# A change to a kernel

A Trainium2 kernel in Tile. Each change is traced through the code before it is run; then its result is given, and at the end why.

## The inputs

From the reference program:

~~~python
D_MODEL = 2048
BATCH = 1
SEQ = 256
DEPTH = 1
DEC_BATCH = 1
DEC_SEQ = 32
PAST_LEN = 512
CHUNK = 64
D_POOL = 1024
POOL_WINDOWS = (2, 4, 8, 16)
N_POOL_GROUPS = 4
POOL_GROUP = D_POOL // N_POOL_GROUPS
POOL_HIST = max(POOL_WINDOWS) - 1
D_SSD = 2048
SSD_HEAD_DIM = 64
SSD_HEADS = D_SSD // SSD_HEAD_DIM
SSD_GROUPS = 2
HEADS_PER_GROUP = SSD_HEADS // SSD_GROUPS
D_STATE = 128
SSD_CONV = 4
CONV_DIM = D_SSD + 2 * SSD_GROUPS * D_STATE
D_MIX = D_POOL + D_SSD
D_IN_PROJ = D_POOL + D_SSD + CONV_DIM + SSD_HEADS
D_FF = 5632
FFN_CONV = 3
EPS = 1e-6
kernel_name = "pool_ssd_hybrid_streaming_step"
_drawn_inputs = setup_inputs
def setup_inputs(seed: int = 0) -> dict:
    key = jax.random.key(seed)
    ks = jax.random.split(key, 32)
    f32 = jnp.float32
    nrm = lambda k, shape, sc: jax.random.normal(k, shape, f32) * sc
    gain = lambda k, shape: 1.0 + 0.1 * jax.random.normal(k, shape, f32)
    dt0 = jnp.exp(jax.random.uniform(ks[10], (DEPTH, SSD_HEADS), f32, np.log(1e-3), np.log(1e-1)))
    return {
        "x_prompt": nrm(ks[0], (BATCH, SEQ, D_MODEL), 1.0),
        "x_sample": nrm(ks[1], (DEC_BATCH, DEC_SEQ, D_MODEL), 1.0),
        "cache_pool": nrm(ks[2], (DEPTH, DEC_BATCH, POOL_HIST, D_POOL), 1.0),
        "state_ssd_conv": nrm(ks[3], (DEPTH, DEC_BATCH, SSD_CONV - 1, CONV_DIM), 1.0),
        "state_ssd": nrm(ks[4], (DEPTH, DEC_BATCH, SSD_HEADS, SSD_HEAD_DIM, D_STATE), 0.1),
        "state_ffn_conv": nrm(ks[5], (DEPTH, DEC_BATCH, FFN_CONV - 1, 2 * D_FF), 1.0),
        "norm_mix_pre": gain(ks[6], (DEPTH, D_MODEL)),
        "w_in": nrm(ks[7], (DEPTH, D_MODEL, D_IN_PROJ), D_MODEL ** -0.5),
        "w_pool": nrm(ks[8], (DEPTH, N_POOL_GROUPS, POOL_GROUP, POOL_GROUP), POOL_GROUP ** -0.5),
        "pool_scale": gain(ks[9], (DEPTH, D_POOL)),
        "ssd_conv_w": nrm(ks[11], (DEPTH, SSD_CONV, CONV_DIM), SSD_CONV ** -0.5),
        "ssd_conv_b": nrm(ks[12], (DEPTH, CONV_DIM), 0.02),
        "ssd_dt_bias": dt0 + jnp.log(-jnp.expm1(-dt0)),
        "ssd_a_log": jnp.log(jax.random.uniform(ks[13], (DEPTH, SSD_HEADS), f32, 1.0, 16.0)),
        "ssd_d": gain(ks[14], (DEPTH, SSD_HEADS)),
        "ssd_norm": gain(ks[15], (DEPTH, D_SSD)),
        "w_out": nrm(ks[16], (DEPTH, D_MIX, D_MODEL), D_MIX ** -0.5),
        "norm_mix_post": gain(ks[17], (DEPTH, D_MODEL)),
        "norm_ffn_pre": gain(ks[18], (DEPTH, D_MODEL)),
        "w_up": nrm(ks[19], (DEPTH, D_MODEL, 2 * D_FF), D_MODEL ** -0.5),
        "ffn_conv_w": nrm(ks[20], (DEPTH, FFN_CONV, 2 * D_FF), FFN_CONV ** -0.5),
        "ffn_conv_b": nrm(ks[21], (DEPTH, 2 * D_FF), 0.02),
        "w_down": nrm(ks[22], (DEPTH, D_FF, D_MODEL), D_FF ** -0.5),
        "norm_ffn_post": gain(ks[23], (DEPTH, D_MODEL)),
    }
def setup_inputs(seed=0):
    import zlib
    import numpy as np
    out = dict(_drawn_inputs(seed))
    spreads = {}
    factors = {'ffn_conv_b': 3.462}
    for name, (base, spread) in spreads.items():
        noise = np.random.default_rng([zlib.crc32(name.encode()), seed]).standard_normal(out[name].shape)
        drawn = base * np.exp(spread * noise) if base else spread * noise
        out[name] = __import__('jax').numpy.asarray(drawn.astype(out[name].dtype))
    for name, factor in factors.items():
        out[name] = (out[name] * factor).astype(out[name].dtype)
    return out
~~~

## The kernel

This version passes the check below. Parts that the changes do not touch are left out, as marked.

~~~python
from contextlib import ExitStack
import concourse.bass as bass
import concourse.tile as tile
from concourse import mybir
from concourse._compat import with_exitstack
from concourse.masks import make_identity
F32 = mybir.dt.float32
F32R = mybir.dt.float32r
AF = mybir.ActivationFunctionType
ALU = mybir.AluOpType
AX = mybir.AxisListType
PSUM = bass.MemoryType.PSUM
DRAM = bass.MemoryType.DRAM
P = 128
TC = {"schedule_with_timeline_sim": True}
D_MODEL = 2048
NP_ = 256
NS = 32
NT = NP_ + NS
D_POOL = 1024
D_SSD = 2048
CONV = 2560
HEADS = 32
D_FF = 5632
EPS = 1e-6
KD = D_MODEL // P
NX = D_SSD // P
NF = D_FF // P
NXC = CONV // P
NU = D_POOL // P
BLK = ((0, P), (P, P), (NP_, NS))
WINDOWS = (2, 4, 8, 16)
HALF = NF // 2
MW = 416
EVAC = 100
FIRST = ((0, 1), (1, 1), (2, 1), (3, 1), (4, 2), (6, 2), (8, 2), (10, 3), (13, 3))
STORES = {3: 0, 9: 4, 15: 10}
BUSY = (7, 5)
PARAMETERS = 6
XS_RATE = (0, 0, 1, 0, 1, 0, 1, 0)
Z_RATE = (1, 0, 1, 1, 0, 1, 1, 0)
TAIL = NT - P
@with_exitstack
def body(
    ctx: ExitStack,
    tc: tile.TileContext,
    x_prompt,
    x_sample,
    cache_pool,
    state_ssd_conv,
    state_ssd,
    state_ffn_conv,
    norm_mix_pre,
    w_in,
    w_pool,
    pool_scale,
    ssd_conv_w,
    ssd_conv_b,
    ssd_dt_bias,
    ssd_a_log,
    ssd_d,
    ssd_norm,
    w_out,
    norm_mix_post,
    norm_ffn_pre,
    w_up,
    ffn_conv_w,
    ffn_conv_b,
    w_down,
    norm_ffn_post,
    y_prompt,
    y_sample,
    new_pool_p,
    new_pool_s,
    new_sconv_p,
# ... lines 76 to 80 left out
):
    nc = tc.nc
    act, dve, pool, pe, sp = nc.scalar, nc.vector, nc.gpsimd, nc.tensor, nc.sync
    def rows(ap):
        return ap.rearrange("o (t p) -> (o t) p", p=P)
    def rows3(ap):
        return ap.rearrange("o r (t p) -> (o r t) p", p=P)
    def rows4(ap):
        return ap.rearrange("o b r (t p) -> (o b r t) p", p=P)
    const = ctx.enter_context(tc.tile_pool(name="const", bufs=1))
    wpool = ctx.enter_context(tc.tile_pool(name="wpool", bufs=4))
    apool = ctx.enter_context(tc.tile_pool(name="apool", bufs=16))
    bpool = ctx.enter_context(tc.tile_pool(name="bpool", bufs=20))
    acc_ps = ctx.enter_context(tc.tile_pool(name="acc_ps", bufs=5, space=PSUM))
    aux_ps = ctx.enter_context(tc.tile_pool(name="aux_ps", bufs=3, space=PSUM))
    dram = ctx.enter_context(tc.tile_pool(name="dram", bufs=1, space=DRAM))
    def aux(shape, name):
        return aux_ps.tile(shape, F32, tag="aux", name=name)
    def atile(name):
        return apool.tile([P, 2, NT], F32R, tag="a", name=name)
    def btile(name):
        return bpool.tile([P, NT], F32, tag="b", name=name)
    def split_from(a, src, scale=None):
        if scale is None:
            act.activation(a[:, 0, :], src, AF.Copy)
            dve.tensor_tensor(a[:, 1, :], src, a[:, 0, :].bitcast(F32), op=ALU.subtract)
        else:
            return (
                act.activation(a[:, 0, :], src, AF.Copy, scale=scale),
                dve.scalar_tensor_tensor(
                    a[:, 1, :], src, scale, a[:, 0, :].bitcast(F32), op0=ALU.mult, op1=ALU.subtract
                ),
            )
    ahead = [0]
    def fetch_w(view, kb, nk, c0, nc_, pin=False):
        raw = wpool.tile([P, nk, nc_], F32, tag="raw", name="raw")
        with tc.high_priority(offset=ahead[0]):
            ins = sp.dma_start(out=raw, in_=view[:, kb : kb + nk, c0 : c0 + nc_])
            if pin:
                tc.keep_in_program_order(ins)
        return raw
    def split_w(raw, kb, nk, nc_, after=(), pin=False):
        out = []
        step = min(nk, 1024 // nc_)
        for k in range(0, nk, step):
            n = min(step, nk - k)
            hi = wpool.tile([P, n, nc_], F32R, tag="hi", name="whi")
            lo = wpool.tile([P, n, nc_], F32R, tag="lo", name="wlo")
            with ExitStack() as order:
                order.enter_context(tc.high_priority(offset=ahead[0]))
                for ins in after:
                    order.enter_context(tc.issue_after(ins.ins))
                parts = (
                    act.activation(hi, raw[:, k : k + n, :], AF.Copy),
                    dve.tensor_tensor(lo, raw[:, k : k + n, :], hi.bitcast(F32), op=ALU.subtract),
                )
                if pin:
                    for ins in parts:
                        tc.keep_in_program_order(ins)
            out.append([(kb + k + i, hi[:, i, :], lo[:, i, :]) for i in range(n)])
        return out
    def split_narrow(raw, kb, nk, nc_, pin):
        pin = tc.keep_in_program_order if pin else lambda ins: ins
        both = xin.tile([P, nk, 2, nc_], F32R, tag="both", bufs=2, name="both")
        pin(act.activation(both[:, :, 0, :], raw, AF.Copy))
        pin(dve.tensor_tensor(both[:, :, 1, :], raw, both[:, :, 0, :].bitcast(F32), op=ALU.subtract))
        return [(kb + k, both[:, k, :, :].rearrange("p r c -> p (r c)")) for k in range(nk)]
    def mm3(out, wh, wl, a, start, stop):
        pe.matmul(out, wh, a[:, 0, :], start=start, stop=False)
        pe.matmul(out, wh, a[:, 1, :], start=False, stop=False)
        pe.matmul(out, wl, a[:, 0, :], start=False, stop=stop)
    def project(view, groups, acts, ksplit, before=None, done=None, spare=(), hold=(), behind=None):
        n_all = sum(-(-w // P) for _, w in groups)
        accs = [acc_ps.tile([P, NT], F32, tag="acc", name="acc") for m in range(n_all - len(spare))]
        accs.extend(spare)
        k_first, k_last = ksplit[0][0], ksplit[-1][0] + ksplit[-1][1] - 1
        after = before(*ksplit[0]) if before else None
        for i, (kb, n) in enumerate(ksplit):
            raws = [fetch_w(view, kb, n, c0, w) for c0, w in groups]
            nxt = None
            if before and i + 1 < len(ksplit):
                nxt = before(*ksplit[i + 1])
            m0 = 0
            for raw, (c0, w) in zip(raws, groups):
                parts = split_w(raw, kb, n, w, ((after or ()) if m0 else ()) + (hold if i else ()))
                for q, part in enumerate(parts):
                    for m in range(w // P):
                        c = slice(m * P, (m + 1) * P)
                        with ExitStack() as order:
                            if behind and part[-1][0] == k_last and m0 + m + 1 == n_all:
                                order.enter_context(tc.issue_after(behind[-1].ins))
                            for k, hi, lo in part:
                                mm3(accs[m0 + m], hi[:, c], lo[:, c], acts[k], k == k_first, k == k_last)
                        if done and i + 1 == len(ksplit) and q + 1 == len(parts):
                            done(m0 + m, accs[m0 + m])
                m0 += w // P
            after = nxt
        return accs
    def blocks_out(d, t, src, pool_):
        s = pool_.tile([P, NT], F32, tag="blocks", bufs=1, name="blocks")
        dve.transpose(s, src)
        dv = d[:, t * P : (t + 1) * P].rearrange("(j r) (i f) -> i r j f", r=32, f=32)
        for i in range(4):
            sp.dma_start(out=dv[i], in_=s[32 * i : 32 * (i + 1), :].rearrange("r (j f) -> r j f", f=32))
    K16 = [(0, 8), (8, 8)]
    ident = const.tile([P, P], F32, name="ident")
    make_identity(nc, ident)
    ones = const.tile([P, P], F32, name="ones")
    pool.memset(ones, 1.0)
    tri = const.tile([P, P], F32, name="tri")
# ... lines 191 to 194 left out
    xin = start.enter_context(tc.tile_pool(name="xin", bufs=1))
    busy = xin.tile([P, NT], F32R, name="busy")
    for o, n in BLK:
        tc.keep_in_program_order(dve.tensor_copy(busy[:, o : o + n], ones[:, 0:n]))
    xs_ = xin.tile([P, D_MODEL], F32, name="xs_")
    tc.keep_in_program_order(dve.memset(xs_[: P - NS, : 2 * P], 0.0))
    eps_t = const.tile([P, 1], F32, name="eps_t")
    pool.memset(eps_t, EPS)
    warm = const.tile([P, 1], F32, name="warm")
    rec = const.tile([P, 16], F32, name="rec")
    for t in range(16):
        pool.memset(rec[:, t : t + 1], 1.0 / (t + 1))
    scan_one = const.tile([HEADS, NT], F32, name="scan_one")
# ... lines 208 to 211 left out
    NE = 4
    ebuf = []
    for i in range(NE):
        e = const.tile([P, 326], F32, name=f"ebuf{i}")
        pool.memset(e, 0.0)
        ebuf.append(e)
    g0_in = xin.tile([KD, P], F32, name="g0_in")
    act.dma_start(out=g0_in, in_=rows(norm_mix_pre))
    pb_in = xin.tile([108, P], F32, name="pb_in")
# ... lines 221 to 224 left out
    xt = xin.tile([P, 2, D_MODEL], F32, name="xt")
    tc.keep_in_program_order(act.dma_start(out=xs_[P - NS :, : 2 * P], in_=x_sample[0][:, : 2 * P]))
    tc.keep_in_program_order(act.activation(warm, eps_t, AF.Copy))
    busy_ps = aux([P, NT], "busy_ps")
    def keep_busy(n):
        for _ in range(n):
            tc.keep_in_program_order(pe.matmul(busy_ps, busy[:, 0:P], busy, start=True, stop=True))
    xpv = x_prompt.rearrange("o (b p) d -> p (o b) d", p=P)
    pa_in = xin.tile([124, P], F32, name="pa_in")
# ... lines 234 to 237 left out
    pc_in = xin.tile([120, P], F32, name="pc_in")
    pool.dma_start(out=pc_in, in_=rows4(cache_pool))
    hp = const.tile([HEADS, 3], F32, name="hp")
    for i, v in enumerate((ssd_dt_bias, ssd_a_log, ssd_d)):
        pool.dma_start(out=hp[:, i : i + 1], in_=v.rearrange("o h -> h o"))
    pf_in = xin.tile([NF * 2, 6, P], F32, name="pf_in")
# ... lines 244 to 248 left out
    def columns(src, n, name):
        o = const.tile([P, n], F32, name=name)
        p_ = aux([P, n], "pt")
        pe.transpose(p_, src, ident[:n, :n])
        dve.tensor_copy(o, p_)
        return o
    keep_busy(BUSY[0])
    g_mix_pre = columns(g0_in, KD, "g0")
    xn = []
    xT = xin.tile([P, KD, NT], F32, name="xT")
    xT_d = dram.tile([P, KD, NT], F32, name="xT_d")
    def input_load(kb, n):
        c = slice(kb * P, (kb + n) * P)
        tc.keep_in_program_order(sp.dma_start(out=xt[:, :, c], in_=xpv[:, :, c]))
    def input_tile(t):
        p_ = aux([P, NT], "pt")
        c = slice(t * P, (t + 1) * P)
        pin = tc.keep_in_program_order if t < 4 else lambda ins: ins
        pin(pe.transpose(p_[:, 0:P], xt[:, 0, c], ident))
        pin(pe.transpose(p_[:, P:NP_], xt[:, 1, c], ident))
        pin(pe.matmul(p_[:, NP_:NT], xs_[:, c], ident[:, P - NS :], start=True, stop=True))
        a = atile("xn")
        xn.append(a)
        def split():
            pin(act.activation(a[:, 0, :], p_, AF.Copy, scale=g_mix_pre[:, t : t + 1]))
            pin(dve.scalar_tensor_tensor(
                a[:, 1, :], p_, g_mix_pre[:, t : t + 1], a[:, 0, :].bitcast(F32), op0=ALU.mult, op1=ALU.subtract
            ))
        def keep():
            pin(dve.tensor_copy(xT[:, t, :], p_))
            if t in STORES:
                c = slice(STORES[t], t + 1)
                act.dma_start(out=xT_d[:, c, :], in_=xT[:, c, :])
        return split, keep
    def parameters():
        pb = columns(pb_in, 108, "pb")
        g_mix_post = pb[:, 60:76]
        g_ffn_pre = pb[:, 76:92]
        g_ffn_post = pb[:, 92:108]
        pa = columns(pa_in, 124, "pa")
        pah = const.tile([P, 100], F32, name="pah")
        act.activation(pah, pa[:, 0:100], AF.Copy, scale=0.5)
        p_scale = pa[:, 100:108]
        g_ssd = const.tile([P, NX], F32, name="g_ssd")
        act.activation(g_ssd, pa[:, 108:124], AF.Copy, scale=0.5)
        pc = columns(pc_in, 120, "pc")
        pf = const.tile([P, 6, NF * 2], F32, name="pf")
        for i in range(0, 6, 3):
            p_ = aux([P, 3, NF * 2], "ptf")
            for j in range(3):
                pe.transpose(p_[:, j, :], pf_in[:, i + j, :], ident[: NF * 2, : NF * 2])
            dve.tensor_copy(pf[:, i : i + 3, :], p_)
        return pb, pah, g_mix_post, g_ffn_pre, g_ffn_post, pa, p_scale, g_ssd, pc, pf
    win = w_in.rearrange("o (k p) c -> p (o k) c", p=P)
    O_Z, O_X = D_POOL, D_POOL + D_SSD
    O_B = O_X + D_SSD
    NB = 512
    first = [acc_ps.tile([P, NT], F32, tag="acc", name="acc") for _ in range(5)]
    raws = {}
    def first_load(i):
        if i < len(FIRST):
            kb, n = FIRST[i]
            input_load(kb, n)
            raws[i] = fetch_w(win, kb, n, O_B, NB + HEADS, pin=True)
    for i in range(3):
        if i == 2:
            c = slice(2 * P, D_MODEL)
            tc.keep_in_program_order(sp.dma_start(out=xs_[P - NS :, c], in_=x_sample[0][:, c]))
        first_load(i)
    def first_tiles(i):
        if i == PARAMETERS:
            prm.extend(parameters())
        return [input_tile(t) for t in range(FIRST[i][0], sum(FIRST[i]))] if i < len(FIRST) else []
    prm = []
    steps = first_tiles(0)
    keep_busy(BUSY[1])
    for i, (kb, n) in enumerate(FIRST):
        first_load(i + 3)
        pin = i < 4
        ahead_steps = first_tiles(i + 1) if i else []
        for split, _ in steps:
            split()
        raw = raws.pop(i)
        parts = split_w(raw[:, :, :NB], kb, n, NB, pin=pin)
        for _, keep in steps:
            keep()
        narrow = split_narrow(raw[:, :, NB:], kb, n, HEADS, pin)
        if not i:
            (_, hi, lo), = parts.pop()
            for w, r in ((hi, 0), (hi, 1), (lo, 0)):
                if w is lo:
                    ahead_steps = first_tiles(1)
                for m in range(4):
                    tc.keep_in_program_order(pe.matmul(
                        first[m], w[:, m * P : (m + 1) * P], xn[0][:, r, :], start=w is hi and not r, stop=False
                    ))
        for part in parts:
            for m in range(4):
                c = slice(m * P, (m + 1) * P)
                for k, hi, lo in part:
                    mm3(first[m], hi[:, c], lo[:, c], xn[k], k == 0, k == KD - 1)
        for k, both in narrow:
            o = first[4][: 2 * HEADS, :]
            pe.matmul(o, both, xn[k][:, 0, :], start=k == 0, stop=False)
            pe.matmul(o, both, xn[k][:, 1, :], start=False, stop=k == KD - 1)
        steps = ahead_steps
    ahead[0] = 200
    sel = const.tile([HEADS, 2], F32, name="sel")
    pick = const.tile([HEADS, NX], F32, name="pick")
    id32 = ident[:HEADS, :HEADS]
    tc.keep_in_program_order(dve.tensor_reduce(sel, id32.rearrange("h (t r) -> h r t", r=2), axis=AX.X, op=ALU.add))
    tc.keep_in_program_order(dve.tensor_reduce(pick, id32.rearrange("h (t r) -> h t r", r=2), axis=AX.X, op=ALU.add))
    sel64 = const.tile([HEADS, 2, 64], F32, name="sel64")
    dve.tensor_copy(sel64, sel.unsqueeze(2).broadcast_to([HEADS, 2, 64]))
    ssum = xin.tile([P, 3], F32, name="ssum")
    pool.memset(ssum, 1.0)
    junk = xin.tile([P, D_MODEL], F32, name="junk")
    for b in range(2):
        act.activation(junk, xt[:, b, :], AF.Square, accum_out=ssum[:, b : b + 1])
    act.activation(junk[P - NS :, :], xs_[P - NS :, :], AF.Square, accum_out=ssum[P - NS :, 2:3])
    rs = xin.tile([P, 3], F32, name="rs")
    act.activation(rs, ssum, AF.Sqrt, bias=eps_t, scale=1.0 / D_MODEL)
    dve.reciprocal(rs, rs)
    p_ = aux([P, NT], "prs")
    for b, (o, n) in enumerate(BLK):
        pe.matmul(p_[:, o : o + n], rs[:, b : b + 1].broadcast_to([P, P]), ident[:, P - n :], start=True, stop=True)
    rstd = const.tile([P, NT], F32, tag="spread", bufs=3, name="rstd")
    dve.tensor_copy(rstd, p_)
    pb, pah, g_mix_post, g_ffn_pre, g_ffn_post, pa, p_scale, g_ssd, pc, pf = prm
    start.close()
    mixer = ExitStack()
    mp = mixer.enter_context(tc.tile_pool(name="mixer", bufs=1))
    sc_stage = const.tile([P, 2, 3, NXC], F32, name="sc_stage")
    np_stage = const.tile([P, 2, 15, NU], F32, name="np_stage")
    hist_c = pb[:, 0:60].rearrange("p (r t) -> p r t", t=NXC)
    hist_u = pc.rearrange("p (r t) -> p r t", t=NU)
    cw = pah[:, 0:80].rearrange("p (r t) -> p r t", t=NXC)
    cb_ = pah[:, 80:100]
    n_conv = [0]
    def conv_in(i, p_):
        e = ebuf[n_conv[0] % NE]
        n_conv[0] += 1
        with tc.high_priority(offset=EVAC):
            dve.tensor_tensor(e[:, 3:259], p_[:, :NP_], rstd[:, :NP_], op=ALU.mult)
            dve.tensor_tensor(e[:, 262:294], p_[:, NP_:], rstd[:, NP_:], op=ALU.mult)
        pool.tensor_copy(e[:, 259:262], hist_c[:, :, i])
        return e
    def conv_out(i, e, out):
# ... lines 397 to 399 left out
        c = mp.tile([P, 291], F32, tag="conv", bufs=2, name="conv")
# ... lines 401 to 405 left out
        th = mp.tile([P, 291], F32, tag="tanh", bufs=2, name="tanh")
# ... lines 407 to 409 left out
    v = mp.tile([HEADS, NT], F32, tag="z", bufs=4, name="v")
    dve.tensor_tensor(v, first[4][:HEADS, :], rstd[:HEADS, :], op=ALU.mult)
    v_lo = mp.tile([HEADS, NT], F32, tag="sq", bufs=2, name="v_lo")
    dve.tensor_tensor(v_lo, first[4][HEADS : 2 * HEADS, :], rstd[HEADS : 2 * HEADS, :], op=ALU.mult)
    dve.tensor_tensor(v, v, v_lo, op=ALU.add)
    bc_in = [conv_in(NX + i, first[i]) for i in range(4)]
    xs_ps = [project(win, [(O_X, 256)], xn, K16)]
    xs_in = {}
    def htile(name, n=NT, tag=None):
        return mp.tile([HEADS, n], F32, tag=tag or name, name=name, bufs={"z": 4}.get(tag, 2) if tag else 1)
# ... lines 420 to 443 left out
    g = mp.tile([HEADS, 4, MW], F32, tag="m", bufs=2, name="g")[:, 0, :]
# ... lines 445 to 453 left out
    g_d = dram.tile([HEADS, MW], F32, name="g_d")
    sp.dma_start(out=g_d, in_=g)
    dec = htile("dec", tag="gsum")
    for (o, n), go, last in zip(BLK, (0, 256, 384), (255, 383, 415)):
        act.activation(dec[:, o : o + n], g[:, go : go + n], AF.Exp, bias=g[:, last : last + 1], scale=-1.0)
    dve.tensor_tensor(dec, dec, dt, op=ALU.mult)
    tok = mp.tile([P, 3, 2, HEADS], F32, name="tok")
    tokd = const.tile([P, 3, HEADS], F32, name="tokd")
    for b, (o, go) in enumerate(((0, 0), (P, 256), (TAIL, MW - P))):
        p_ = aux([P, 3, HEADS], "ptok")
        pe.transpose(p_[:, 0, :], g[:, go : go + P], id32)
        pe.transpose(p_[:, 1, :], dt[:, o : o + P], id32)
# ... lines 466 to 473 left out
    p_ = aux([P, 2 * NX], "phv")
    pe.matmul(p_, sel64.rearrange("h r q -> h (r q)"), hv, start=True, stop=True)
    dcol = const.tile([P, 2 * NX], F32, name="dcol")
    dve.tensor_copy(dcol, p_)
# ... lines 478 to 482 left out
    b_d = dram.tile([NT, 2 * P], F32, name="b_d")
    cbt = mp.tile([P, 2, MW], F32, name="cbt")
    pool.memset(cbt, 0.0)
    for gi in range(2):
        blocks_out(b_d, gi, bc[gi], mp)
        p_ = aux([P, MW], "pcb")
        pe.matmul(p_[:, 0:256], bc[gi][:, 0:P], bc[2 + gi][:, 0:NP_], start=True, stop=True)
        pe.matmul(p_[:, 256:384], bc[gi][:, P:NP_], bc[2 + gi][:, P:NP_], start=True, stop=True)
        pe.matmul(p_[:, 384:], bc[gi][:, TAIL:], bc[2 + gi][:, NP_:], start=True, stop=True)
        dve.tensor_tensor(cbt[:, gi, 0:128], p_[:, 0:128], tri, op=ALU.mult)
        dve.tensor_copy(cbt[:, gi, 128:256], p_[:, 128:256])
# ... lines 494 to 501 left out
    def ssd_first(q):
        gb = mp.tile([P, 4, MW], F32, tag="gb", bufs=2, name="gb")
        sp.dma_start(out=gb, in_=g_d[4 * q : 4 * q + 4, :].unsqueeze(0).broadcast_to([P, 4, MW]))
        h0 = mp.tile([P, 2 * P], F32, tag="h0", bufs=2, name="h0")
        for i in range(4):
            sp.dma_start(
                out=h0[32 * i : 32 * (i + 1), :].rearrange("j (b n) -> j b n", n=32),
                in_=h0r[2 * P * q : 2 * P * (q + 1), 32 * i : 32 * (i + 1)].rearrange("(b j) n -> j b n", j=32),
            )
        h0t = mp.tile([P, 2, P], F32, tag="h0t", bufs=2, name="h0t")
        dve.transpose(h0t.rearrange("p i c -> p (i c)"), h0)
        ce = mp.tile([P, 4, NS], F32, tag="ce", bufs=2, name="ce")
# ... lines 514 to 517 left out
    def ssd_quad(q):
# ... lines 519 to 522 left out
        xk = mp.tile([P, 3, 2 * P], F32, tag="xk", bufs=1, name="xk")
        c = slice(2 * q * P, (2 * q + 2) * P)
        sp.dma_start(out=xk[:, 0:2, :], in_=xs_d[:NP_, c].rearrange("(b p) c -> p b c", p=P))
        sp.dma_start(out=xk[:, 2, :], in_=xs_d[TAIL:, c])
        xw = mp.tile([P, 3, 2 * P], F32, tag="xw", bufs=2, name="xw")
        w = tok[:, :, 1, 4 * q : 4 * q + 4].unsqueeze(3).broadcast_to([P, 3, 4, 64])
# ... lines 529 to 531 left out
        m = mp.tile([P, 4, MW], F32, tag="m", bufs=2, name="m")
        for j in range(4):
            for b, (lo_, hi_) in enumerate(((0, 256), (256, 384), (384, MW))):
                h = 4 * q + j
                act.activation(
# ... lines 537 to 541 left out
        for i in range(2):
            y = aux([P, NT], "py")
            ys.append(y)
            for k in range(4):
                for j in range(2):
                    h = 2 * i + j
                    c = slice(64 * j, 64 * j + 64)
                    f_ = slice(64 * h, 64 * h + 64)
                    if k == 0:
                        ins = pe.matmul(y[c, 0:256], xw[:, 0, f_], m[:, h, 0:256], start=True, stop=False)
                    elif k == 1:
                        ins = pe.matmul(y[c, 128:256], xw[:, 1, f_], m[:, h, 256:384], start=False, stop=True)
                    elif k == 2:
                        ins = pe.matmul(y[c, 256:], xw[:, 2, f_], m[:, h, 384:], start=True, stop=False)
                    else:
                        ins = pe.matmul(y[c, 256:], h0t[:, i, c], ce[:, h, :], start=False, stop=True)
                    if i or k or j:
                        tc.keep_in_program_order(ins)
        if q + 1 < NX // 2:
            ssd_first(q + 1)
        for i in range(2):
            t = 2 * q + i
            dve.scalar_tensor_tensor(xs[t], xs[t], dcol[:, t : t + 1], ys[i], op0=ALU.mult, op1=ALU.add)
    def token_sums(p_, sq, first_, last_, pin=False):
        for b, o in enumerate((0, P, NT - P)):
            ins = pe.matmul(
                p_[:, b : b + 1], sq[:, o : o + P], ones[:, 0:1],
                start=first_ and b == 0, stop=last_ and b == 2, skip_group_check=True,
            )
            if pin:
                tc.keep_in_program_order(ins)
    def token_rstd(p_, scale, name):
        o = const.tile([P, 3], F32, tag="trs", bufs=2, name=name)
        act.activation(o, p_[:, 0:3], AF.Sqrt, bias=eps_t, scale=scale)
        dve.reciprocal(o, o)
        return o
    spread_last = []
    def spread(rs, name, pin=False, out=None):
        p_ = aux([P, NT], name) if out is None else out
        for b, (o, n) in enumerate(BLK):
            ins = pe.matmul(
                p_[:, o : o + n], rs[:, b : b + 1].broadcast_to([P, P]), ident[:, P - n :], start=True, stop=True
            )
            spread_last[:] = [ins]
            if pin:
                tc.keep_in_program_order(ins)
        return p_
    def rstd_all(sq, scale, name):
        p_ = aux([P, 4], "psum_t")
        token_sums(p_, sq, True, True)
        return spread(token_rstd(p_, scale, name), name)
    def copy_out(p_, pool_, name):
        o = pool_.tile([P, NT], F32, tag="spread", bufs=3, name=name)
        act.activation(o, p_, AF.Copy)
        return o
    def sq_add(accum, src, pool_, first_):
        if first_:
            act.activation(accum, src, AF.Square)
        else:
            q = pool_.tile([P, NT], F32, tag="sq", bufs=2, name="sq")
            act.activation(q, src, AF.Square)
            pool.tensor_tensor(accum, accum, q, op=ALU.add)
    gsum = [mp.tile([P, NT], F32, tag="gsum", bufs=2, name="gsum") for _ in range(2)]
    zs = {}
    def gate_in(t, p_):
        z = mp.tile([P, NT], F32, tag="z", bufs=4, name="z")
        with tc.high_priority(offset=EVAC):
            dve.tensor_tensor(z, p_, rstd, op=ALU.mult)
        zs[t] = z
    def gate_silu(t):
        th = mp.tile([P, NT], F32, tag="tanh", bufs=2, name="tanh_z")
        act.activation(th, zs[t], AF.Tanh, scale=0.5)
        dve.scalar_tensor_tensor(zs[t], th, 1.0, zs[t], op0=ALU.add, op1=ALU.mult)
    def gate_mul(t):
        dve.tensor_tensor(xs[t], xs[t], zs[t], op=ALU.mult)
        sq_add(gsum[t // 8], xs[t], mp, t % 8 == 0)
    def xs_evac(i, ps):
        for j in range(2):
            xs_in[2 * i + j] = conv_in(2 * i + j, ps[j])
    def xs_conv(i):
        for j in range(2):
            o = btile("xs")
            conv_out(2 * i + j, xs_in[2 * i + j], o)
            blocks_out(xs_d, 2 * i + j, o, mp)
            xs.append(o)
    xs_d = dram.tile([NT, D_SSD], F32, name="xs_d")
# ... lines 628 to 632 left out
    def run_quads(n):
        for _ in range(n):
            if quads and 2 * quads[0] + 1 < len(xs):
                done[0] = 2 * quads[0] + 1
                ssd_quad(quads.pop(0))
    def run_gates():
        while gates and gates[0] in zs and gates[0] <= done[0]:
            gate_mul(gates.pop(0))
    for i in range(1, NX // 2):
        ps = project(win, [(O_X + 256 * i, 256)], xn, K16)
        xs_evac(i, ps)
        xs_conv(i - 1)
        run_quads(XS_RATE[i])
    for i in range(NX // 2):
        ps = project(win, [(O_Z + 256 * i, 256)], xn, K16)
        for j in range(2):
            gate_in(2 * i + j, ps[j])
# ... lines 650 to 662 left out
    run_gates()
    assert not gates and not quads
    def state_out(stage, n, outs, pool_):
        for s in range(2):
            p_ = aux([n, P], "pso")
            pe.transpose(p_, stage[:, s, :], ident)
            o = pool_.tile([P, P], F32, tag="so", bufs=2, name="so")
            act.activation(o[:n, :], p_, AF.Copy)
            sp.dma_start(out=outs[s], in_=o[:n, :])
    ups = [project(win, [(768, 256)], xn, K16)]
    rg.append(copy_out(rstd_all(gsum[1], 0.25 / 1024, "rg1"), const, "rg1_"))
    mixer.close()
    outp = ExitStack()
    op_ = outp.enter_context(tc.tile_pool(name="outp", bufs=1))
    ubuf = []
    for i in range(4):
        e = op_.tile([P, 350], F32, name=f"ubuf{i}")
# ... lines 680 to 685 left out
    def pool_in(i, p_):
        u = u_of[i] = ubuf[n_u[0] % 4]
        n_u[0] += 1
        with tc.high_priority(offset=EVAC):
            dve.tensor_tensor(u[:, 15:271], p_[:, :NP_], rstd[:, :NP_], op=ALU.mult)
            dve.tensor_tensor(u[:, 286:318], p_[:, NP_:], rstd[:, NP_:], op=ALU.mult)
        pool.tensor_copy(u[:, 271:286], hist_u[:, :, i])
    def pool_tile(i):
# ... lines 694 to 699 left out
        while k < w:
            s = op_.tile([P, 318], F32, tag="win", bufs=3, name="win")
# ... lines 702 to 706 left out
        d = op_.tile([P, NT], F32, tag="dpool", bufs=2, name="dpool")
        dve.scalar_tensor_tensor(d[:, :NP_], cur[:, 15:271], 1.0 / w, u[:, 15:271], op0=ALU.mult, op1=ALU.subtract)
        dve.scalar_tensor_tensor(d[:, NP_:], cur[:, 286:318], 1.0 / w, u[:, 286:318], op0=ALU.mult, op1=ALU.subtract)
        a = op_.tile([P, 2, NT], F32R, tag="du", bufs=4, name="du")
# ... lines 711 to 713 left out
    def pool_group(i):
        raw = fetch_w(wpv, 2 * i, 2, 0, 256)
        wq = split_w(raw, 0, 2, 256)[0]
        for j in range(2):
            o = acc_ps.tile([P, NT], F32, tag="acc", name="acc")
            c = slice(j * P, (j + 1) * P)
            for k, hi, lo in wq:
                mm3(o, hi[:, c], lo[:, c], uin[2 * i + k], k == 0, k == 1)
            a = op_.tile([P, 2, NT], F32R, name=f"mixp{2 * i + j}")
            split_from(a, o, p_scale[:, 2 * i + j : 2 * i + j + 1])
            mix[2 * i + j] = a
    for n, i in enumerate((3, 2, 1, 0)):
        ps = ups.pop() if n == 0 else project(win, [(256 * i, 256)], xn, K16)
        for j in range(2):
            pool_in(2 * i + j, ps[j])
# ... lines 729 to 742 left out
    xT = op_.tile([P, KD, NT], F32, name="xT2")
    x1 = []
    msum = op_.tile([P, NT], F32, name="msum")
    p_m = aux([P, 4], "psum_m")
    tc.keep_in_program_order(act.activation(warm, eps_t, AF.Sqrt))
    last_sq = []
    def mix_out(p_):
        m = len(x1)
        o = btile("mg")
        if m < KD - 2:
            sq_add(msum, p_, op_, m == 0)
        else:
            q = op_.tile([P, NT], F32, name=f"msq{m}")
            with tc.high_priority(offset=400):
                act.activation(q, p_, AF.Square)
            last_sq.append(q)
        if m == KD - 1:
            for i, q in enumerate(last_sq):
                token_sums(p_m, q, False, i == 1, pin=True)
        act.activation(o, p_, AF.Copy, scale=g_mix_post[:, m : m + 1])
        x1.append(o)
    btok = op_.tile([P, 2, 3, P], F32, name="btok")
    for gi in range(2):
        c = slice(gi * P, (gi + 1) * P)
        sp.dma_start(out=btok[:, gi, 0:2, :], in_=b_d[:NP_, c].rearrange("(b p) c -> p b c", p=P))
        pool.memset(btok[: P - NS, gi, 2, :], 0.0)
        sp.dma_start(out=btok[P - NS :, gi, 2, :], in_=b_d[NP_:, c])
    def state_in(t, spare=False):
        if spare:
            xw, a = btile("xw_p"), btile("xw_s")
            xp, xq, h = xw[:, : 2 * P], a[:, :P], a[:, P : 2 * P]
        else:
            a = op_.tile([P, 2, NT], F32R, tag="du", bufs=4, name="xw")
            a = a.rearrange("p r c -> p (r c)").bitcast(F32)
            xp, xq, h = a[:, : 2 * P], a[:, 2 * P : 3 * P], a[:, 3 * P : 4 * P]
        c = slice(t * P, (t + 1) * P)
        w = tokd[:, :, 2 * t : 2 * t + 2]
        pool.dma_start(out=xp.rearrange("p (b c) -> p b c", b=2), in_=xs_d[:NP_, c].rearrange("(b p) c -> p b c", p=P))
        pool.dma_start(out=xq, in_=xs_d[TAIL:, c])
        pool.dma_start(out=h, in_=h0v[:, t, :])
        for x_, w_, n in ((xp, w[:, 0:2, :], 2), (xq, w[:, 2:3, :], 1)) if spare else ((a[:, : 3 * P], w, 3),):
            o = x_.rearrange("p (b r q) -> p b r q", b=n, r=2)
            dve.tensor_tensor(o, o, w_.unsqueeze(3).broadcast_to([P, n, 2, 64]), op=ALU.mult)
        dve.tensor_scalar(h, h, dcol[:, NX + t : NX + t + 1], None, op0=ALU.mult)
        return xp, xq, h
    def state_mm(t, xp, xq, h, pin=False):
        gi = t // 8
        st = acc_ps.tile([P, 2, P], F32, tag="acc", name="pst")
        for o, x_, b in ((0, xp[:, :P], 0), (0, xp[:, P:], 1), (1, xq, 2)):
            ins = pe.matmul(st[:, o, :], x_, btok[:, gi, b, :], start=b != 1, stop=b != 0)
            if pin:
                tc.keep_in_program_order(ins)
        ho = op_.tile([P, 318], F32, tag="win", bufs=3, name="ho")[:, : 2 * P].rearrange("p (r c) -> p r c", r=2)
        act.activation(ho, st, AF.Copy)
        pool.tensor_tensor(ho[:, 1, :], ho[:, 1, :], h, op=ALU.add)
        sp.dma_start(out=hpv[:, t, :], in_=ho[:, 0, :])
        sp.dma_start(out=hsv[:, t, :], in_=ho[:, 1, :])
    LATE = NX - 6
    late_in = []
    def mix_before(g):
        def hook(kb, n):
            if g == 0 and kb == 0:
                pool_group(0)
            if g == 7 and kb == 0:
                token_sums(p_m, msum, True, False)
        return hook
    for grp in ((0, 1), (2,), (3,), (4,), (5,), (6,), (7,)):
# ... lines 810 to 813 left out
        if grp[0] < 6:
            for t in range(LATE * (grp[0] - 2) // 4, LATE * (grp[0] - 1) // 4) if grp[0] else ():
                state_mm(t, *state_in(t))
        elif grp[0] == 6:
            late_in = [state_in(t, t >= LATE + 4) for t in range(LATE, NX)]
        if grp[0] == 0:
            sp.dma_start(out=xT, in_=xT_d)
            state_out(sc_stage.rearrange("p s r t -> p s (r t)"), 60, (rows4(new_sconv_p), rows4(new_sconv_s)), op_)
            state_out(np_stage.rearrange("p s r t -> p s (r t)"), 120, (rows4(new_pool_p), rows4(new_pool_s)), op_)
    rm_t = token_rstd(p_m, 1.0 / D_MODEL, "rm")
    for t in range(LATE, LATE + 2):
        state_mm(t, *late_in[t - LATE], pin=True)
    rm_p = spread(rm_t, "rm", pin=True)
    for t in range(LATE + 2, NX):
        state_mm(t, *late_in[t - LATE], pin=True)
    up_acc = [aux([P, NT], "acc_x") for _ in range(2)]
    hn = []
    late = []
    xsum = op_.tile([P, NT], F32, name="xsum")
    squares = {}
    for s in range(KD + 2):
        if s == 2:
            rm = copy_out(rm_p, const, "rm_")
        if s < KD:
            tc.keep_in_program_order(dve.tensor_tensor(x1[s], x1[s], rm_p if s < 3 else rm, op=ALU.mult))
            tc.keep_in_program_order(dve.tensor_tensor(x1[s], x1[s], xT[:, s, :], op=ALU.add))
        if 0 <= s - 1 < KD:
            t = s - 1
# ... lines 842 to 846 left out
            )
            tc.keep_in_program_order(lo)
            if t == 0:
                late.extend((hi, lo))
            q = xsum if t == 0 else op_.tile([P, NT], F32, tag="sq", bufs=2, name="sq")
            act.activation(q, x1[t], AF.Square)
            squares[t] = q
            hn.append(a)
        if 0 < s - 2:
            tc.keep_in_program_order(dve.tensor_tensor(xsum, xsum, squares.pop(s - 2), op=ALU.add))
    norm_2 = []
    def ffn_rstd():
        if not norm_2:
            p_r = aux([P, NT + 4], "psum_r")
            token_sums(p_r[:, NT:], xsum, True, True)
            with tc.high_priority(offset=800):
                rs = token_rstd(p_r[:, NT:], 1.0 / D_MODEL, "r2")
                norm_2.append(copy_out(spread(rs, "r2", out=p_r[:, :NT]), const, "r2_"))
        return norm_2[0]
    x1d = dram.tile([NT, D_MODEL], F32, name="x1d")
    outp.close()
    ffn = ExitStack()
    fp = ffn.enter_context(tc.tile_pool(name="ffn", bufs=1))
    wuv = w_up.rearrange("o (k p) c -> p (o k) c", p=P)
    wdv = w_down.rearrange("o (k p) c -> p (o k) c", p=P)
    fc_stage = fp.tile([P, 2, 2, 2 * NF], F32, name="fc_stage")
    nconv = [0]
    def fconv(i, p_):
# ... lines 875 to 884 left out
        c = fp.tile([P, 290], F32, tag="fc", bufs=6, name="fc")
# ... lines 886 to 890 left out
    def finish_pair(cg, cv):
        act.activation(cg, cg, AF.Silu)
        fr = fp.tile([P, NT], F32, tag="fr", bufs=2, name="fr")
        dve.tensor_tensor(fr[:, :NP_], cg[:, :NP_], cv[:, :NP_], op=ALU.mult)
        dve.tensor_tensor(fr[:, NP_:], cg[:, 258:], cv[:, 258:], op=ALU.mult)
        a = fp.tile([P, 2, NT], F32R, tag="fa", bufs=23, name="fa")
        split_from(a, fr)
        f.append(a)
    conv_ = {}
    def up(tiles, spare=()):
        each = [(kind, j0 + i) for kind, j0, n in tiles for i in range(n)]
        def out(m, p_):
            kind, j = each[m]
            conv_[kind, j] = fconv(kind * NF + j, p_)
        project(
            wuv, [(kind * D_FF + j * P, n * P) for kind, j, n in tiles], hn,
            [(0, 4), (4, 4), (8, 4), (12, 4)] if spare else K16, done=out, spare=spare,
            hold=tuple(late) if spare else (), behind=spread_last if spare else None,
        )
    def up_half(lo_, hi_):
        for j in range(lo_, hi_, 2):
            if j == 0:
                up(((0, 0, 2), (1, 0, 2), (0, 2, 2), (1, 2, 1)), up_acc)
            else:
                if j != 2:
                    up(((0, j, 2),))
                up(((1, j, 2),) if j != 2 else ((1, 3, 1),))
                for t in range(j - 2, j) if j <= KD else ():
                    blocks_out(x1d, t, x1[t], fp)
            for q in range(j, j + 2):
                finish_pair(conv_.pop((0, q)), conv_.pop((1, q)))
    part = []
    up_half(0, HALF)
    for m in range(0, KD, 2):
        for p_ in project(wdv[:, 0:HALF, :], [(m * P, 256)], f[:HALF], [(0, 8), (8, 8), (16, 6)]):
            o = btile("part")
# ... lines 927 to 929 left out
    for s, o_ in enumerate((new_fconv_p, new_fconv_s)):
# ... lines 931 to 933 left out
        so = fp.tile([2 * NF, 2, P], F32, tag="fso", bufs=1, name="fso")
        act.activation(so, p_, AF.Copy)
        sp.dma_start(out=o_.rearrange("o b r (t p) -> t (o b r) p", p=P), in_=so)
    f2 = f[HALF:]
    fsum = fp.tile([P, NT], F32, tag="fc", bufs=6, name="fsum")
    tc.keep_in_program_order(act.activation(warm, eps_t, AF.Sqrt))
    xr = []
    for q in range(4):
        for b in range(2):
            t = apool.tile([P, 512], F32, tag="a", name="xr")
            sp.dma_start(out=t, in_=x1d[b * P : (b + 1) * P, 512 * q : 512 * (q + 1)])
            xr.append(t)
    xr_s = apool.tile([P, 512], F32, tag="a", name="xr_s")
    for q in range(4):
        sp.dma_start(out=xr_s[NS * q : NS * (q + 1), :], in_=x1d[NP_:NT, 512 * q : 512 * (q + 1)])
    ft = [apool.tile([P, 512], F32, tag="a", name="ft") for _ in range(6)]
    ft += [bpool.tile([P, NT], F32, tag="b", name="ft3") for _ in range(2)]
    ft_s = apool.tile([P, 512], F32, tag="a", name="ft_s")
    p_f = aux([P, 4], "psum_f")
    fd = dram.tile([NT, D_MODEL], F32, name="fd")
    last = {}
    def to_tokens(t):
        if t < KD - 2:
            blocks_out(fd, t, part[t], fp)
            q, n = t // 4, (t % 4 + 1) * P
            if t % 4 == 3 or t == KD - 3:
                c = slice(512 * q, 512 * q + n)
                for b in range(2):
                    sp.dma_start(out=ft[2 * q + b][:, :n], in_=fd[b * P : (b + 1) * P, c])
                sp.dma_start(out=ft_s[NS * q : NS * (q + 1), :n], in_=fd[NP_:NT, c])
            return
        j = t - KD + 2
        if j == 0:
            last.update({b: aux([P, 2 * P], "pft") if b == 2 else acc_ps.tile([P, 2 * P], F32, tag="acc", name="pft") for b in range(3)})
        for b, (o, n) in enumerate(BLK):
            c = slice(j * P, (j + 1) * P)
            if b == 2:
                pe.matmul(last[b][P - NS :, c], part[t][:, o : o + n], ident, start=True, stop=True)
            else:
                pe.transpose(last[b][:, c], part[t][:, o : o + n], ident)
        if j == 1:
            act.activation(ft_s[P - NS :, 2 * P :], last[2][P - NS :, :], AF.Copy)
    def feature_sums(sq, first_, last_):
        for b in range(2):
            pe.matmul(
                p_f[:, b : b + 1], sq[:, b * P : (b + 1) * P], ones[:, 0:1],
                start=first_ and b == 0, stop=False, skip_group_check=True,
            )
        for q in range(4):
            pe.matmul(
                p_f[NS * q : NS * q + NS, 2:3], sq[:, NP_:], ones[:, 0:1],
                start=False, stop=last_ and q == 3, skip_group_check=True,
            )
    def down_out(t, p_):
        dve.tensor_tensor(part[t], part[t], p_, op=ALU.add)
        if t < KD - 2:
            sq_add(fsum, part[t], fp, t == 0)
        else:
            q = fp.tile([P, NT], F32, tag="fr", bufs=2, name="fsq")
            with tc.high_priority(offset=400):
                act.activation(q, part[t], AF.Square)
            feature_sums(q, False, t == KD - 1)
        act.activation(part[t], part[t], AF.Copy, scale=g_ffn_post[:, t : t + 1])
    n_tok = [0]
    for m in range(0, KD, 2):
        def hook(kb, n):
            if m and kb == 16:
                while n_tok[0] < m:
                    to_tokens(n_tok[0])
                    n_tok[0] += 1
            if m == KD - 2 and kb == 16:
                feature_sums(fsum, True, False)
# ... lines 1006 to 1012 left out
    def y_out(q, b):
        x = xr[2 * q + b]
        f_ = ft[2 * q + b]
        for o, n, src in (
            ((0, 512, f_),) if q < 3 else ((0, 2 * P, f_[:, : 2 * P]), (2 * P, 2 * P, last[b]))
        ):
            c = slice(o, o + n)
            dve.scalar_tensor_tensor(x[:, c], src, rf[:, b : b + 1], x[:, c], op0=ALU.mult, op1=ALU.add)
        sp.dma_start(out=y_prompt[0][b * P : (b + 1) * P, 512 * q : 512 * (q + 1)], in_=x)
# ... lines 1022 to 1029 left out
_INS = [
# ... lines 1031 to 1035 left out
_OUTS = [
# ... lines 1037 to 1039 left out
def kernel(**inputs):
# ... lines 1041 to 1045 left out
    for name in _INS:
        a = _np.ascontiguousarray(inputs[name])
        arrays[f"in_{name}"] = a
        args.append(nc.dram_tensor(f"in_{name}", a.shape, mybir.dt.from_np(a.dtype), kind="ExternalInput").ap())
    for i, shape in enumerate(_OUTS):
        args.append(nc.dram_tensor(f"out_{i}", shape, F32, kind="ExternalOutput").ap())
# ... lines 1052 to 1056 left out
~~~

## The check

Each version is built for the chip and then run in the instruction-level simulator with its race detector on. The run must end, and the outputs must be finite and agree with the reference within bounds. A version can fail by a data race, a semaphore race, a deadlock, NaN or inf, wrong values, a read of memory that it has not written, or a refusal by the build. The simulator fills memory that was never written with NaN and refuses most reads of bytes that still belong to an earlier tile. Tile gives a tile its slot at its first write; tiles of one tag take their slots in the order in which the code first writes them, while other ready work may be reordered; a deadlock over slots is found when the kernel is built.

## Change 1, to the kernel above

~~~diff
--- before.py
+++ after.py
@@ -33,10 +33,9 @@
 HALF = NF // 2
 MW = 416
 EVAC = 100
-FIRST = ((0, 1), (1, 1), (2, 1), (3, 1), (4, 2), (6, 2), (8, 2), (10, 3), (13, 3))
+FIRST = ((0, 1), (1, 1), (2, 1), (3, 1), (4, 2), (6, 2), (8, 2), (10, 2), (12, 2), (14, 2))
 STORES = {3: 0, 9: 4, 15: 10}
 BUSY = (7, 5)
-PARAMETERS = 6
 XS_RATE = (0, 0, 1, 0, 1, 0, 1, 0)
 Z_RATE = (1, 0, 1, 1, 0, 1, 1, 0)
 TAIL = NT - P
@@ -141,7 +140,7 @@
         return out
     def split_narrow(raw, kb, nk, nc_, pin):
         pin = tc.keep_in_program_order if pin else lambda ins: ins
-        both = xin.tile([P, nk, 2, nc_], F32R, tag="both", bufs=2, name="both")
+        both = xin.tile([P, nk, 2, nc_], F32R, name="both")
         pin(act.activation(both[:, :, 0, :], raw, AF.Copy))
         pin(dve.tensor_tensor(both[:, :, 1, :], raw, both[:, :, 0, :].bitcast(F32), op=ALU.subtract))
         return [(kb + k, both[:, k, :, :].rearrange("p r c -> p (r c)")) for k in range(nk)]
@@ -304,35 +303,35 @@
     O_B = O_X + D_SSD
     NB = 512
     first = [acc_ps.tile([P, NT], F32, tag="acc", name="acc") for _ in range(5)]
-    raws = {}
-    def first_load(i):
-        if i < len(FIRST):
-            kb, n = FIRST[i]
-            input_load(kb, n)
-            raws[i] = fetch_w(win, kb, n, O_B, NB + HEADS, pin=True)
-    for i in range(3):
-        if i == 2:
+    raws = [wpool.tile([P, 4, NB], F32, tag="raw", name="raw") for _ in range(4)]
+    raw_dt = xin.tile([P, KD, HEADS], F32, name="raw_dt")
+    for i, (kb, n) in enumerate(FIRST):
+        input_load(kb, n)
+        k = slice(kb, kb + n)
+        tc.keep_in_program_order(
+            sp.dma_start(out=raws[kb // 4][:, kb % 4 : kb % 4 + n, :], in_=win[:, k, O_B : O_B + NB])
+        )
+        if i == 1:
             c = slice(2 * P, D_MODEL)
             tc.keep_in_program_order(sp.dma_start(out=xs_[P - NS :, c], in_=x_sample[0][:, c]))
-        first_load(i)
+        if i == 5:
+            tc.keep_in_program_order(sp.dma_start(out=raw_dt, in_=win[:, :, O_B + NB : O_B + NB + HEADS]))
     def first_tiles(i):
-        if i == PARAMETERS:
-            prm.extend(parameters())
         return [input_tile(t) for t in range(FIRST[i][0], sum(FIRST[i]))] if i < len(FIRST) else []
     prm = []
+    dt_parts = []
     steps = first_tiles(0)
     keep_busy(BUSY[1])
     for i, (kb, n) in enumerate(FIRST):
-        first_load(i + 3)
         pin = i < 4
         ahead_steps = first_tiles(i + 1) if i else []
         for split, _ in steps:
             split()
-        raw = raws.pop(i)
-        parts = split_w(raw[:, :, :NB], kb, n, NB, pin=pin)
+        parts = split_w(raws[kb // 4][:, kb % 4 : kb % 4 + n, :], kb, n, NB, pin=pin)
         for _, keep in steps:
             keep()
-        narrow = split_narrow(raw[:, :, NB:], kb, n, HEADS, pin)
+        narrow = split_narrow(raw_dt, 0, KD, HEADS, False) if i + 3 == len(FIRST) else ()
+        dt_parts.extend(narrow)
         if not i:
             (_, hi, lo), = parts.pop()
             for w, r in ((hi, 0), (hi, 1), (lo, 0)):
@@ -347,11 +346,13 @@
                 c = slice(m * P, (m + 1) * P)
                 for k, hi, lo in part:
                     mm3(first[m], hi[:, c], lo[:, c], xn[k], k == 0, k == KD - 1)
-        for k, both in narrow:
+        while dt_parts and dt_parts[0][0] < kb + n:
+            k, both = dt_parts.pop(0)
             o = first[4][: 2 * HEADS, :]
             pe.matmul(o, both, xn[k][:, 0, :], start=k == 0, stop=False)
             pe.matmul(o, both, xn[k][:, 1, :], start=False, stop=k == KD - 1)
         steps = ahead_steps
+    prm.extend(parameters())
     ahead[0] = 200
     sel = const.tile([HEADS, 2], F32, name="sel")
     pick = const.tile([HEADS, NX], F32, name="pick")
~~~

### Trace

**Step 1. Hunks in order.**
- `FIRST` goes from nine entries to ten: four singles, then `(4, 2)` up to `(14, 2)`. `PARAMETERS` goes.
- `split_narrow`: `both` loses its tag and `bufs=2`, so it takes the `bufs=1` of `xin`.
- Loads: four `raw` tiles `[P, 4, NB]` and one `raw_dt` `[P, KD, HEADS]`. All SP loads are issued before the compute loop. `first_load` goes.
- `first_tiles` no longer calls `parameters()`.
- Compute loop: `split_w` reads slices of `raws[kb // 4]`. `split_narrow` runs once, under `i + 3 == len(FIRST)`. Its parts queue in `dt_parts`.
- The matmuls into `first[4]` are drained by a `while`.
- `parameters()` moves behind the loop (`aux` tag, `const`, `xin`).

**Step 2. Does the new `FIRST` cover every block, and stay inside a raw tile?**
Entries 0 to 3 cover k = 0, 1, 2, 3. Then come 4-5, 6-7, 8-9, 10-11, 12-13 and 14-15, so all 16 appear once.
The slice is `raws[kb // 4][:, kb % 4 : kb % 4 + n, :]`. First trip: kb 0, `raws[0][:, 0:1]`. Middle trip: kb 6, `raws[1][:, 2:4]`. Last: kb 14, `raws[3][:, 2:4]`. None passes 4.
The source `win[:, k, O_B : O_B + NB]` is [128, n, 512], which matches. In that loop `k` is a slice, and every later use rebinds it. The reading slice in `split_w` is the same expression, so each byte read is one that its load wrote.
`input_load(kb, n)` still fills columns `kb * P` to `(kb + n) * P` of `xt`, all 2048 in the end.

**Step 3. The sample rows.**
Before, the second `xs_` load came at i == 2 ahead of `first_load(2)`, hence after loads 0 and 1. Now it follows load 1 under `i == 1`. That is the same position on SP, and tile 2 is the first reader of those columns. The zeroing of rows 0 to 95 beyond column 256 is not in the printed lines; the diff does not touch it.

**Step 4. Can the early loads jam on slots?**
Tag `raw` has `bufs=4`, and four tiles are first written in order 0, 1, 2, 3 with nothing using the tag before. All pinned SP loads therefore find a slot at once; `xt` and `raw_dt` are single tiles. No load waits for compute, so the pinned SP order cannot close a cycle.
The fifth `raw` tile belongs to `xs_ps = [project(win, [(O_X, 256)], xn, K16)]`. It needs the release of `raws[0]`, whose last readers are the splits of trip 3. Those need loads, the ACT and DVE work they are pinned behind, and `hi`/`lo` slots, of which trips 0 to 3 take one each of the four. The chain ends.
Slot size: 4·512·4 = 8192 B, equal to the `[P, 8, 256]` that `project` uses.

**Step 5. The split weights.**
`step = min(nk, 1024 // 512)` is 1 or 2, so each trip gives one `hi` and one `lo` of at most 4096 B. For i = 0 the list has one part with one tuple, so `(_, hi, lo), = parts.pop()` unpacks. The inner loop over `parts` is then empty, and k = 0 is done by the special block with `start=w is hi and not r`, as before.

**Step 6. Are the dt columns right?**
`len(FIRST)` is 10, so `split_narrow` runs at i = 7, (10, 2). `raw_dt` was loaded whole after load 5, [128, 16, 32], from `O_B + NB`, where the old code's `raw[:, :, NB:]` began. Inside, `both` is [128, 16, 2, 32]; ACT writes half 0 and DVE half 1, covering all of it. The result is sixteen pairs, k = 0 to 15.
Trip 7: `kb + n` = 12, so k = 0..11 drain, with `start=k == 0` on the first. `first_tiles(8)` has already run, so `xn` holds 14 tiles. Trip 8: bound 14, k = 12 and 13. Trip 9: bound 16, k = 14 and 15, with `stop=k == KD - 1`. Earlier trips see an empty list. Every k is used once, in order, two matmuls each, as before.
`both` is allocated once, so losing `bufs=2` costs no wait.

**Step 7. `first[4]` starts late; is its bank sound?**
Its first write now falls in trip 7. Five `acc` slots exist, and `first` takes all five, with indices 0 to 3 written earlier and 4 last, still in code order. No other `acc` tile is written before it.
The Trainium skill's PSUM page says that a starting matmul clears the bits over its whole bank for the quadrants written. Each of the five tiles owns a bank, so groups 0 to 3, still open, lose nothing.

**Step 8. Aux slots and the prefetch.**
Three `aux` slots serve `busy_ps` and the input tiles. Trip 5 has tiles 6 and 7 pending while tiles 8 and 9 are transposed: four for three slots. Can this lock? Tile 9's transpose waits for tile 6's `split` and `keep`. Those read only tile 6's PSUM, `g_mix_pre` and fresh `xn`/`xT` space, and nothing of tile 9. They are unpinned from t = 4, so they can be scheduled first. The old list asked for more, with (8, 2) beside (10, 3). For t < 4 a single tile is ahead at a time.
`apool` has 16 slots for exactly 16 `xn` tiles.

**Step 9. `parameters()` moved.**
Its results go to `prm`, unpacked at `pb, pah, g_mix_post, ... = prm`, which follows the new call. Does anything in the loop need them? The splits use `g_mix_pre`, from `columns(g0_in, KD, "g0")` earlier. The inputs `pb_in`, `pa_in`, `pc_in` and `pf_in` live in `xin`, and `start.close()` comes after the call. Its `aux` tiles are each read by a copy right behind. The only pinned neighbours are the `sel` and `pick` reductions, which read none of its results; their pin only puts them behind its last DVE copy.

**Step 10. Stores.**
`STORES` keys 3, 9 and 15 end in trips 3, 6 and 9. `keep` runs in tile order, so `xT[:, 4:10]` is complete when tile 9 stores it.

**Step 11. Space.**
`xin` gains `raw_dt` 2048 B and `both` 4096 B, and loses 2·3·2·32·4 = 1536 B: +4608 B. Printed `xin` tiles: busy 1152, xs_ 8192, four 512 B inputs 2048, pf_in 3072, xt 16384, xT 18432, junk 8192, raw_dt and both 6144, small tiles about 24, in all 63640 B. The pool `outp` opens later beside the same permanent pools. It holds ubuf 5600, win 3816, dpool 2304, du 9216, mixp 18432, xT2 18432, msum 1152, msq 2304, btok 3072, xsum 1152, sq 2304, so 1024: 68808 B. Since that one fits, the enlarged `xin` fits with about 5 KB in hand. Unseen lines near `xin` could hold a small tile; on the printed ones, space holds.

**Step 12. Operands and ordering.**
SP moves DRAM to SBUF with 128 partitions; ACT and DVE work in SBUF; the stationary operand is the contiguous [128, 64] view as before. The reads of `raws` and `raw_dt` follow their loads in program order, so Tile puts the waits in.

**Step 13. Weighing.**
No suspicion led to a failure. The riskiest new access is the late drain of `dt_parts` against `xn`, closed by `dt_parts[0][0] < kb + n` with `xn` already one entry ahead. Next is the `xin` growth, bounded by `outp`. The forecast is that the version passes, with a small remainder for unseen tiles and slot scheduling.

Verdict before the run: it passes the check (chance of passing: 88 in 100).

### Result

The version passed the check.

## Why change 1 passed

A near version read memory that it had not written, or went out of bounds:

~~~text
RuntimeError: Attempt to read data for sbuf tensor xn_476 (id: 65) accessed memory that's uninitialized
~~~

From that version to this one:

~~~diff
--- before.py
+++ after.py
@@ -318,6 +318,4 @@
             tc.keep_in_program_order(sp.dma_start(out=raw_dt, in_=win[:, :, O_B + NB : O_B + NB + HEADS]))
     def first_tiles(i):
-        if i + 2 == len(FIRST):
-            prm.extend(parameters())
         return [input_tile(t) for t in range(FIRST[i][0], sum(FIRST[i]))] if i < len(FIRST) else []
     prm = []
@@ -349,5 +347,5 @@
                 for k, hi, lo in part:
                     mm3(first[m], hi[:, c], lo[:, c], xn[k], k == 0, k == KD - 1)
-        while dt_parts and dt_parts[0][0] < len(xn):
+        while dt_parts and dt_parts[0][0] < kb + n:
             k, both = dt_parts.pop(0)
             o = first[4][: 2 * HEADS, :]
@@ -355,4 +353,5 @@
             pe.matmul(o, both, xn[k][:, 1, :], start=False, stop=k == KD - 1)
         steps = ahead_steps
+    prm.extend(parameters())
     ahead[0] = 200
     sel = const.tile([HEADS, 2], F32, name="sel")
~~~

The delicate place is the late drain of `dt_parts` into `first[4]`. `input_tile` runs `xn.append(a)` at once, but the tile's bytes are written only when its `split()` is called, one trip later. At i = 7, (10, 2), `first_tiles(8)` has already appended tiles 12 and 13, so `len(xn)` is 14, while `split()` has run only for tiles 0 to 11. The passing line `dt_parts[0][0] < kb + n` stops at 12, and trip 8 takes 12 and 13 after their splits, trip 9 takes 14 and 15.

The near version tested `< len(xn)`. At trip 7 it therefore also traced the matmuls on `xn[12][:, 0, :]` and `xn[13]`, ahead of the writes in program order. A dependency tracker orders a read behind earlier writes only, so nothing could hold these back. The message "sbuf tensor xn_476 ... accessed memory that's uninitialized" fits that; the tile is likely `xn[12]`, since the message gives no index. The deciding rule, that a list entry is not a written tile, comes from the code; the refusal comes from the message.

On a chip. No chip run of this version is shown, and a pass in the simulator leaves that open.

The trace in hindsight. The forecast was right. Step 6 decided it: its bounds 12, 14 and 16 per trip recount correctly. Its support is thin, though: "`xn` holds 14 tiles" shows that the tiles exist, not that they are written, and step 13's "with `xn` already one entry ahead" names the very lead that sank the near version. The missing fact is that `split()` for k below `kb + n` is called before the drain. The space sums recount to 63640 and 68808, 5168 apart; step 11 rested partly on left-out lines, and step 3 left the zeroing of `xs_` to them. The pass settles the space and slot doubts of steps 8 and 11 for the build.

To carry over. When matmuls are deferred into a queue and drained by a bound, check that the bound counts tiles whose write has already been issued in program order, not tiles merely appended to a list by a prefetch.
